# A change to a kernel

A Trainium2 kernel in raw Bass. Each change is traced through the code before it is run; then its result is given, and at the end why.

## The inputs

From the reference program:

~~~python
D_MODEL = 1024
BATCH = 1
SEQ = 256
DEPTH = 1
D_MIX = D_MODEL
SB_HEADS = 8
SB_HEAD_DIM = 64
SB_WIDTH = SB_HEADS * SB_HEAD_DIM
POOL_WINDOWS = (2, 4, 8, 16)
POOL_GROUPS = len(POOL_WINDOWS)
POOL_WIDTH = D_MIX - SB_WIDTH
POOL_GROUP_DIM = POOL_WIDTH // POOL_GROUPS
IN_PROJ_COLS = 3 * SB_WIDTH + POOL_WIDTH
Q_BLOCK = 128
N_MEM = 256
MEM_HEADS = 4
MEM_HEAD_DIM = D_MODEL // MEM_HEADS
N_EXPERTS = 32
TOP_K = 4
D_FF = D_MODEL
SWIGLU_LIMIT = 7.0
SWIGLU_ALPHA = 1.702
MOE_BLOCK = 128
RMS_EPS = 1e-5
PLE_DIM = 256
RMS_EPS_2 = 1e-6
A_HEAD_DIM = 64
A_HEADS = D_MODEL // 128
A_WIDTH = A_HEADS * A_HEAD_DIM
MOBA_BLOCK = 256
MOBA_TOPK = 3
Q_CHUNK = 16
REL_BUCKETS = 32
REL_MAX_EXACT = REL_BUCKETS // 2
REL_MAX_DIST = 128
B_HEAD_DIM = 64
B_HEADS = D_MODEL // 128
B_WIDTH = B_HEADS * B_HEAD_DIM
DECAY_RANK = 64
ICLR_RANK = 64
GN_EPS = 64e-5
A_COLS = 4 * A_WIDTH
RW_COLS = 4 * B_WIDTH + DECAY_RANK + ICLR_RANK
IN_COLS = A_COLS + RW_COLS + 2 * D_MODEL
def setup_inputs(seed=0):
    out = dict(first_inputs(seed))
    for name, value in second_inputs(seed + 1).items():
        if name != "x":
            out[name + "_2"] = value
    return out
def setup_inputs(seed=0):
    import zlib
    import numpy as np
    out = dict(_drawn_inputs(seed))
    spreads = {}
    factors = {'b_expert_in': 7.978, 'b_expert_out': 8.0, 'k_k_2': 3.45, 'ln_x_b_2': 4.35}
    for name, (base, spread) in spreads.items():
        noise = np.random.default_rng([zlib.crc32(name.encode()), seed]).standard_normal(out[name].shape)
        drawn = base * np.exp(spread * noise) if base else spread * noise
        out[name] = jnp.asarray(drawn.astype(out[name].dtype))
    for name, factor in factors.items():
        out[name] = (out[name] * factor).astype(out[name].dtype)
    return out
~~~

## The kernel

This version passes the check below. Parts that the changes do not touch are left out, as marked.

~~~python
import math
from contextlib import ExitStack
import numpy as np
import concourse.bass as bass
from concourse import mybir
D = 1024
S = 256
KT = D // 128
TH = S // 128
SLOTS = 12
SLOT = 2048
PRE_SLOTS = 4
N_EXP = 32
# ... lines 14 to 72 left out
    put("inv_count", np.tile(cnt.reshape(1, -1), (128, 1)))
    put("chunk_reset", np.tile((np.arange(1024) % L != 0)[None, :], (128, 1)))
    return c
def two_blocks(nc, a, out):
    f32, f32r, i32, u32 = mybir.dt.float32, mybir.dt.float32r, mybir.dt.int32, mybir.dt.uint32
    ALU, ACT = mybir.AluOpType, mybir.ActivationFunctionType
    AX = mybir.AxisListType.X
    ctx = ExitStack()
    with ctx:
        def sb(name, shape, dt=f32):
            return ctx.enter_context(nc.sbuf_tensor(name, shape, dt))
        ring = sb("ring", [128, SLOTS * SLOT])
        ring_at = nc.sbuf_base - 4 * SLOTS * SLOT
# ... lines 86 to 93 stand in the diff
        w_router = sb("w_router_sb", [128, KT, N_EXP])
        b_router = sb("b_router_sb", [1, N_EXP])
        stat = sb("stat", [128, 96])
        eps = sb("eps", [128, 4])
        mstat = sb("mstat", [128, 64])
        dec_end = sb("dec_end", [128, NSET])
        lora_w = sb("lora_w", [128, 512])
        rbias = sb("rbias", [33, HEADS])
        lg = sb("lg", [128, TH, N_EXP])
        top8 = sb("top8", [128, TH, 8])
        idx8 = sb("idx8", [128, TH, 8], u32)
        idxf = sb("idxf", [128, TH, 8])
        hot = sb("hot", [128, TH, 4, N_EXP])
        mask = sb("mask", [128, TH, N_EXP])
        gate = sb("gate", [128, TH, N_EXP + 1])
        slot_of = sb("slot_of", [128, TH, N_EXP + 1])
        ov_slot = sb("ov_slot", [128, TH])
        flag = sb("flag", [1, 1], i32)
        def buf(n, lo=0, hi=2048):
            return big[:, 2048 * n + lo:2048 * n + hi]
        def slot(n, lo=0, hi=SLOT):
            return ring[:, SLOT * n + lo:SLOT * n + hi]
        def split_buf(name, n):
            return nc.alloc_sbuf_tensor_at(name, [128, SLOT], f32r, offset=ring_at + 4 * SLOT * n)
# ... lines 118 to 121 left out
        W2_high, W2_rest = [[nc.alloc_sbuf_tensor_at(f"{n}{i}", [128, D], f32r, offset=ring_at + 4 * SLOT * sl + 4 * D * i)
                             for i in range(2)] for n, sl in (("w2_high", 6), ("w2_rest", 7))]
        uTH = split_buf("uT_high", 2)
        assert C_AT["inv_count"] == (C_COLS - 1024, C_COLS)
# ... lines 126 to 132 left out
        def tk(ap, t):
            return ap.rearrange("p (k t) -> p k t", t=t)
        ident, ones = C("ident"), C("ones")
        X, HN = tk(buf(0), D), tk(buf(1), D)
# ... lines 137 to 142 left out
        Z = tk(big[:, 5 * 2048:5 * 2048 + 3072], 384)
        SP = tk(big[:, 5 * 2048 + 3072:8 * 2048], 384)
        mem_rows = tk(buf(5), D)
        mkT, mv_rows = tk(buf(8), S), tk(buf(9), D)
        mqT = tk(buf(3), S)
        prob = tk(buf(5), S)
        probT = tk(buf(6), S)
        xT_e = buf(3, 0, 512).rearrange("p (b h c) -> p b h c", b=4, h=2)
        actT = buf(3, 512, 1024).rearrange("p (b h c) -> p b h c", b=4, h=2)
        y_e, gpT = buf(3, 1024, 1536), buf(3, 1536, 1792)
        g7, u7 = buf(4, 0, 512), buf(4, 512, 1024)
        sig, gu = buf(4, 1024, 1536), buf(4, 1536, 2048)
        act_e = buf(5, 0, 512)
# ... lines 156 to 165 stand in the diff
        qk2 = tk(buf(5), S)
        v2, za = tk(buf(6, 0, 1024), 512), tk(buf(6, 1024), S)
        lora, lora_d, lora_t = buf(7, 0, 256), buf(7, 256, 512), buf(7, 512, 768)
        z_sig = buf(7, 1024)
        p_rows, pT = tk(buf(8, 0, 512), 256), tk(buf(8, 512, 1024), S)
        gate_a, gate_b = tk(buf(1), S), tk(buf(2), S)
        prob2, prob2T = tk(ring[:, 0:3072], 384), tk(ring[:, 3072:6144], 384)
        ya = za
        rT, rw_k, rw_v, rw_z = buf(3, 0, 1024), buf(3, 1024), buf(4, 0, 1024), buf(4, 1024)
        sg, cum, dec, dec_inv, dec_prev, rate, kk, kk_sq = arr[:8]
        k2, kk_inv = arr[14:16]
        bon_in = buf(1, 0, 1024)
# ... lines 178 to 194 left out
        e_rows = tk(slot(0), D)
        yb = tk(yT, S)
        merged = tk(buf(5), S)
        pg_sig = tk(buf(5), D)
# ... lines 199 to 201 left out
        def sem(name):
            return ctx.enter_context(nc.semaphore(name))
        s_x_loaded = sem("s_x_loaded")
        s_mem_loaded = sem("s_mem_loaded")
        s_ring_used = sem("s_ring_used")
# ... lines 207 to 238 left out
        s_o_done = sem("s_o_done")
        s_logits_done = sem("s_logits_done")
# ... lines 241 to 248 left out
        s_b2_loaded = sem("s_b2_loaded")
# ... lines 250 to 305 left out
        s_p_loaded = sem("s_p_loaded")
# ... lines 307 to 309 left out
        s_norm_sq = sem("s_norm_sq")
        s_norm_std = sem("s_norm_std")
        s_norm_rstd = sem("s_norm_rstd")
        s_eps_set = sem("s_eps_set")
        s_z_copied = sem("s_z_copied")
        s_z_abs = sem("s_z_abs")
        s_z_ln = sem("s_z_ln")
        s_arg_ready = sem("s_arg_ready")
        s_mix_sq = sem("s_mix_sq")
        s_pool_scaled = sem("s_pool_scaled")
        s_mix_std = sem("s_mix_std")
        s_mix_rstd = sem("s_mix_rstd")
# ... lines 322 to 328 stand in the diff
        s_bias_read = sem("s_bias_read")
        s_sig_in = sem("s_sig_in")
        s_sig_out = sem("s_sig_out")
        s_lora_mix = sem("s_lora_mix")
        s_rw_mix = sem("s_rw_mix")
        s_za_sig = sem("s_za_sig")
        s_kk_sqrt = sem("s_kk_sqrt")
        s_kk_max = sem("s_kk_max")
        s_wkv_cum = sem("s_wkv_cum")
        s_wkv_exp = sem("s_wkv_exp")
        s_moba_max = sem("s_moba_max")
        s_moba_exp = sem("s_moba_exp")
# ... lines 341 to 351 left out
        s_slot_loaded = {i: sem(f"s_slot_loaded{i}") for i in (0, 1, 2, 3, 4, 5, 6, 8, 10)}
# ... lines 353 to 355 left out
        PRE = [rows_of(w, k, 2) for w in (w_in[:, 0:1024], w_in[:, 1024:], w_kv[:, 0:D], w_kv[:, D:], a["w_out"][0],
# ... lines 357 to 362 left out
                + [rows_of(wi2[:, R0:R0 + 2048], k) for k in range(8)]
                + [rows_of(wi2[:, c:c + 1024], k, 2) for c in (A0, A0 + 1024, G0, G0 + 1024) for k in (0, 2, 4, 6)]
                + [rows_of(a["p_a_2"][0], k, 2) for k in (0, 2)] + [rows_of(a["w_ple_up_2"][0], 0, 2)]
                + [rows_of(a["p_b_2"][0], k, 2) for k in (0, 2)]
                + [rows_of(a[n][0], k, 2) for n in ("w_out_2", "w_ple_gate_2") for k in (0, 2, 4, 6)])
        P_GA, P_GB, P_PA, P_UP, P_PB, P_OUT = 17, 21, 25, 27, 28, 30
        assert len(POST) == 38
        U_RW, U_QK, U_VZ, U_OUT, U_PG, U_END = 1, 17, 25, 33, 41, 49
        USED_RW, USED_QK, USED_VZ, USED_GA, USED_GB = 17, 25, 33, 37, 41
        USED_PA, USED_UP, USED_PB, USED_OUT, USED_PG = 43, 44, 46, 54, 62
        NPRE, PER = len(PRE), 6
        MOE_END = NPRE + PER * N_EXP
# ... lines 375 to 387 stand in the diff
            if n in (30, 31):
                sl = (3, 10)[n - 30]
                return sl, loads_before(sl) + 1
            sl = POST_SLOTS[n % 2]
            return sl, loads_before(sl) + n // 2 + (1 if n < 30 else 0)
        def unit_chunk(u):
            if u == 0:
                return 0, 0
            return (1 + (u - 1) // 2, (u - 1) % 2) if u < U_OUT else (P_OUT + (u - U_OUT) // 2, (u - U_OUT) % 2)
        def used_after(u):
            return u + 1 if u < U_OUT else u + 1 + P_OUT - P_GA
        def view(sl, ap):
            return tk(slot(sl, 0, ap.shape[1] * ap.shape[2]), ap.shape[2])
# ... lines 401 to 404 left out
        @block.sync
        def _(sp):
            for h in range(TH):
                sp.dma_start(X[:, h, :], a["x"][0, 128 * h:128 * h + 128, :]).then_inc(s_x_loaded, 16)
            for n, w in enumerate(PRE):
                if n == PRE_SLOTS:
                    for h in range(TH):
                        sp.dma_start(mem_rows[:, h, :], a["mem"][0, 128 * h:128 * h + 128, :]).then_inc(s_mem_loaded, 16)
                if n >= PRE_SLOTS:
                    sp.wait_ge(s_w_rest, n - PRE_SLOTS + 1)
                sp.dma_start(view(n % PRE_SLOTS, w), w).then_inc(s_slot_loaded[n % PRE_SLOTS], 16)
            def up_rows(e, j):
# ... lines 417 to 443 stand in the diff
                sp.wait_ge(s_ring_used, MOE_END)
                with sp.Fori(0, N_EXP) as e:
                    sp.wait_ge(s_ov_sc, e * (N_BLK - 1) + 1)
                    for j in range(PER):
                        sp.dma_start(pair_slots(j), up_rows(e, j) if j < 4 else down_rows(e, j)).then_inc(s_ov_loaded, 16)
                    sp.dma_start(b1_rows[0:33:32, :], b1[bass.ds(e, 1), :].rearrange("a (b n) -> (a b) n", b=2))\
                      .then_inc(s_ov_loaded, 16)
                sp.wait_ge(s_ov_sc, N_EXP * (N_BLK - 1) + 1)
            for n in POST_ORDER:
# ... lines 453 to 459 stand in the diff
                    sp.wait_ge(s_ring_used, MOE_END + USED_VZ + gone - P_GA + 1)
                else:
                    last = 0 if gone == 0 else 2 * gone if gone < P_GA else U_OUT + 2 * (gone - P_OUT) + 1
                    sp.wait_ge(s_w_rest, NPRE + last + 1)
                sp.dma_start(view(sl, w), w).then_inc(s_slot_loaded[sl], 16)
            for h in range(TH):
                sp.wait_ge(s_out_ready, h + 1)
                sp.dma_start(out[0, 128 * h:128 * h + 128, :], HN[:, h, :]).then_inc(s_out_written, 16)
            sp.wait_ge(s_out_written, 16 * TH)
        @block.tensor
        def _(pe):
            mm, transpose = nc.tensor.matmul, nc.tensor.transpose
            def pre_chunk(n):
                pe.wait_ge(s_w_rest, n + 1)
                return tk(W_high[n % 2][:, :], D), tk(W_rest[n % 2][:, :], D)
            def xT_tile(m, k):
                pe.wait_ge(s_t_rest, 4 * m + k // 2 + 1)
            def post_chunk(n):
                sl, loads = post_slot(n)
                pe.wait_ge(s_slot_loaded[sl], 16 * loads)
                return view(sl, POST[n])
            def transpose_rows(rows, bank):
                ps = banks(bank, 4, S)
                for k in range(KT):
                    for h in range(TH):
                        t = transpose(ps[:, k, 128 * h:128 * h + 128], rows[:, h, 128 * k:128 * k + 128], ident)
                    if k % 4 == 3:
                        t.then_inc(s_norm_tr, 1)
            def stay_busy(bank, n):
                for _ in range(n):
                    mm(PS[:, bank, 0:128], ident, ident, start=True, stop=True)
            def project_rows(bank, xT, k, w, first, last, n=2):
                for h in range(TH):
                    for c in range(n):
                        t = mm(PS[:, bank + n * h + c, :], xT[:, k, 128 * h:128 * h + 128],
                               w[:, 512 * c:512 * c + 512], start=first, stop=last)
# ... lines 496 to 508 left out
            def split_T(wH, wL, c, xH, xL, o, first, last):
                cs = slice(128 * c, 128 * c + 128)
                mm(o, wH[:, cs], xH, start=first, stop=False)
                mm(o, wH[:, cs], xL, start=False, stop=False)
                return mm(o, wL[:, cs], xH, start=False, stop=last)
            def split_rows(wH, wL, cs, xH, xL, o, first, last):
                mm(o, xH, wH[:, cs], start=first, stop=False)
# ... lines 516 to 548 left out
            for n in range(4):
                wH, wL = pre_chunk(C_VU + n)
                for i in range(2):
                    k = 2 * n + i
                    first, last = k == 0, k == KT - 1
                    for h in range(TH):
                        ts = slice(128 * h, 128 * h + 128)
                        split_rows(wH[:, i], wL[:, i], slice(0, 512), hT[0][:, k, ts], hT[1][:, k, ts], PS[:, h, :],
                                   first, last)
                    for j in range(4):
                        t = split_T(wH[:, i], wL[:, i], 4 + j, hT[0][:, k, :], hT[1][:, k, :], banks(2, 2, S)[:, j, :],
                                    first and j % 2 == 0, last and j % 2 == 1)
# ... lines 561 to 601 left out
            for h in range(TH):
                for g in range(4):
                    c = slice(128 * g, 128 * g + 128)
                    t = mm(PS[:, 2 + h, c], pooled[:, g, 128 * h:128 * h + 128], w_pool[:, c], start=g == 0, stop=g == 3)
# ... lines 606 to 640 left out
            for j in range(KT):
# ... lines 642 to 644 left out
                if j % 2 == 1:
                    t.then_inc(s_o_done, 1)
# ... lines 647 to 657 left out
            t.then_inc(s_logits_done, 1)
# ... lines 659 to 670 left out
                for h in range(TH):
                    for c in range(2):
                        t = mm(PS[CAP * c:CAP * c + CAP, 0, :], pick[:, h, :], HN[:, h, 512 * c:512 * c + 512],
                               start=h == 0, stop=h == 1)
                return t
            def turn_x():
                for b in range(4):
                    lo = 256 * (b // 2) + b % 2
                    t = transpose(PS[:, 3, 128 * b:128 * b + 128], x_e[:, lo:lo + 255:2], ident)
                return t
            def up_bias():
                for c in range(2):
# ... lines 683 to 690 stand in the diff
                            t = mm(PS[CAP * c:CAP * c + CAP, 2 + b, :], xT_e[:, 2 * (j % 2) + i, j // 2, :],
                                   w[:, i, D * b + 512 * c:D * b + 512 * c + 512], start=False, stop=j == 3 and i == 1)
                return t
            def turn_gpick():
                for h in range(TH):
                    t = transpose(PS[:, 1, 128 * h:128 * h + 128], gpick[:, h, :], ident)
                return t
            def turn_act():
# ... lines 699 to 706 stand in the diff
                               w[:, i, 512 * c:512 * c + 512], start=n + i == 0, stop=n + i == 4)
                return t
            def scatter():
                for h in range(TH):
                    for c in range(2):
                        t = mm(PS[:, 4 + 2 * h + c, :], gpT[CAP * c:CAP * c + CAP, 128 * h:128 * h + 128],
                               y_e[CAP * c:CAP * c + CAP, :], start=False, stop=True, skip_group_check=True)
                return t
            pe.wait_ge(s_pe_ready, 1)
            gather_rows().then_inc(s_gathered, 1)
# ... lines 717 to 732 stand in the diff
                               b2_all[0:N_EXP, 512 * c:512 * c + 512], start=True, stop=True)
                else:
                    pe.wait_ge(s_y_evac, e)
                    scatter().then_inc(s_scattered, 1)
                pe.wait_ge(s_gp_ready, e + 1)
                turn_gpick().then_inc(s_gpt_done, 1)
                pe.wait_ge(s_pe_ready, e + 2)
                gather_rows().then_inc(s_gathered, 1)
                pe.wait_ge(s_act_ready, e + 1)
                pe.wait_ge(s_gpt_evac, e + 1)
                turn_act().then_inc(s_actT_done, 1)
                pe.wait_ge(s_rows_got, e + 2)
# ... lines 745 to 755 stand in the diff
            over = pe.value_load(flag[0:1, 0:1], min_val=0, max_val=1)
            with pe.If(over > 0):
                NB = N_BLK - 1
                pe.wait_ge(s_xT_ready, N_EXP + 1)
                with pe.Fori(0, N_EXP) as e:
                    pe.wait_ge(s_ov_loaded, (e + 1) * (16 * (PER + 1)))
                    for b in range(NB):
                        pe.wait_ge(s_pe_ready, e * NB + (N_EXP + 1 + b + 1))
                        gather_rows().then_inc(s_gathered, 1)
                        turn_gpick().then_inc(s_gpt_done, 1)
                        pe.wait_ge(s_rows_got, e * NB + (N_EXP + 1 + b + 1))
                        turn_x().then_inc(s_x_turned, 1)
# ... lines 768 to 781 stand in the diff
            stay_busy(0, 32)
            transpose_halves(HN, 0, s_norm_rows, 13)
            stay_busy(5, 4)
            uT = tk(uTH[:, :], S), tk(uTL[:, :], S)
            def post_unit(u):
                pe.wait_ge(s_w_rest, NPRE + u + 1)
                return W2_high[u % 2][:, :], W2_rest[u % 2][:, :]
            def unit_T(u, k, bank, tiles=range(KT)):
                wH, wL = post_unit(u)
                for j in tiles:
                    t = split_T(wH, wL, j, uT[0][:, k, :], uT[1][:, k, :], banks(bank, 4, S)[:, j, :],
                                k == 0 and j % 2 == 0, k == KT - 1 and j % 2 == 1)
# ... lines 794 to 882 left out
                    elif bank_done is not None and k == tiles - 1 and j % 2 == 1:
                        t.then_inc(bank_done, 1)
            def gate_a_part(lo, hi):
                part(P_GA, lo, hi, HT, KT)
            def gate_b_part(lo, hi):
                part(P_GB, lo, hi, HT, KT)
            pe.wait_ge(s_norm_T, 3)
            pe.wait_ge(s_moba_read, 2)
            gate_a_part(0, 16)
            pe.wait_ge(s_a_evac, 2)
            pe.wait_ge(s_moba_p, 1)
            moba_turn(0)
# ... lines 895 to 901 stand in the diff
                for i, n in enumerate(sets):
                    for r in (0, HD):
                        t = mm(out[r:r + HD, i], lhs(n, r), rhs(n, r), start=True, stop=True)
                return t
            def of(x):
                if len(x.shape) == 3:
                    return lambda n, r: x[r:r + HD, :, L * n:L * n + L]
                v = tk(x, L)
                return lambda n, r: v[r:r + HD, n, :]
            def eye_block(n, r):
                return ident[r:r + HD, r:r + HD]
            def half_sets(hf):
# ... lines 914 to 1033 left out
        def _(act):
# ... lines 1035 to 1049 left out
            def half_root(n, h, eps_col, rows, scratch):
                fn(scratch, rows, ACT.Square, accum_out=stat[:, 2 * n + h:2 * n + h + 1]).then_inc(s_norm_sq, 1)
                act.wait_ge(s_norm_sq, 2 * n - 1 + h)
                fn(stat[:, 16 + 2 * n + h:17 + 2 * n + h], stat[:, 2 * n + h:2 * n + h + 1], ACT.Sqrt, scale=1.0 / D,
                   bias=eps[:, eps_col:eps_col + 1]).then_inc(s_norm_std, 1)
            def second_half(n):
                act.wait_ge(s_norm_rstd, 2 * n - 1)
                fn(HN[:, 1, :], X[:, 1, :], ACT.Copy, scale=stat[:, 33 + 2 * n:34 + 2 * n]).then_inc(s_norm_rows, 1)
            def evac_T(m, bank, dst, gain):
                act.wait_ge(s_norm_tr, 2 * m)
                for k in range(4, KT):
                    t = fn(dst[:, k, :], banks(bank, 4, S)[:, k, :], ACT.Copy, scale=P(gain, k) if gain else 1.0)
                t.then_inc(s_norm_T, 1)
            def split_w(n):
                act.wait_ge(s_slot_loaded[n % PRE_SLOTS], 16 * (n // PRE_SLOTS + 1))
                if n >= 2:
                    act.wait_ge(s_ring_used, n - 1)
                fn(W_high[n % 2][:, :], slot(n % PRE_SLOTS), ACT.Copy).then_inc(s_w_high, 1)
            def split_unit(u):
                n, half = unit_chunk(u)
                sl, loads = post_slot(n)
                act.wait_ge(s_slot_loaded[sl], 16 * loads)
                if u >= 2:
                    act.wait_ge(s_ring_used, MOE_END + used_after(u - 2))
                fn(W2_high[u % 2][:, :], slot(sl, D * half, D * half + D), ACT.Copy).then_inc(s_w_high, 1)
            def split_units(lo, hi):
                for u in range(lo, hi):
                    split_unit(u)
            def split_T(m, high, gain):
                ps, dst = banks(0, 4, S), tk(high[:, :], S)
                for k in range(0, KT, 2):
                    if k % 4 == 0:
                        act.wait_ge(s_norm_tr, 2 * m + k // 4 + 1)
                    if gain is None:
                        fn(dst[:, k:k + 2, :], ps[:, k:k + 2, :], ACT.Copy).then_inc(s_t_high, 1)
                        continue
                    fn(dst[:, k, :], ps[:, k, :], ACT.Copy, scale=P(gain, k))
                    fn(dst[:, k + 1, :], ps[:, k + 1, :], ACT.Copy, scale=P(gain, k + 1)).then_inc(s_t_high, 1)
# ... lines 1088 to 1092 left out
            for h in range(TH):
                fn(HN[:, h, :], X[:, h, :], ACT.Square, accum_out=stat[:, h:h + 1]).then_inc(s_norm_sq, 1)
                act.wait_ge(s_norm_sq, h + 1)
                fn(stat[:, 16 + h:17 + h], stat[:, h:h + 1], ACT.Sqrt, scale=1.0 / D, bias=eps[:, 0:1]).then_inc(s_norm_std, 1)
# ... lines 1097 to 1102 left out
            stats(1, [(mem_rows[:, h, :], HN[:, h, :]) for h in range(TH)], D, 0)
# ... lines 1104 to 1182 left out
            act.wait_ge(s_tr_p, 1)
            fn(probT[:, 0:4, :], banks(4, 2, S), ACT.Copy).then_inc(s_pT_evac, 1)
            for b in range(4):
                act.wait_ge(s_o_done, b + 1)
                fn(tk(HTH[:, :], S)[:, 2 * b:2 * b + 2, :], banks(b, 1, S), ACT.Copy).then_inc(s_t_high, 1)
            split_w(26)
            split_w(27)
            warm(ACT.Sqrt)
            for h in range(TH):
                act.wait_ge(s_x_new, 2 + h + 1)
                if h == 0:
                    act.wait_ge(s_norm_tr, 8)
# ... lines 1195 to 1203 stand in the diff
            t.then_inc(s_top_exp, 1)
            def silu_gate():
                return fn(sig, g7, ACT.Sigmoid, scale=1.702)
            def copy_rows():
                return fn(x_e, PS[:, 0, :], ACT.Copy)
            def copy_gpT():
                return fn(gpT, PS[:, 1, 0:256], ACT.Copy)
            def copy_actT():
                return fn(actT, PS[:, 1, :].rearrange("p (b h c) -> p b h c", b=4, h=2), ACT.Copy)
            def copy_y():
                return fn(y_e, PS[:, 0, :], ACT.Copy)
            act.wait_ge(s_gathered, 1)
            copy_rows().then_inc(s_rows_got, 1)
            with act.Fori(0, N_EXP) as e:
# ... lines 1218 to 1225 left out
                act.wait_ge(s_ring_used, e * PER + (NPRE + PER))
# ... lines 1227 to 1229 left out
            with act.If(over > 0):
                NB = N_BLK - 1
                with act.Fori(0, N_EXP * NB) as n:
# ... lines 1233 to 1238 left out
                    act.wait_ge(s_actT_done, n + (N_EXP + 1))
                    copy_actT().then_inc(s_actT_evac, 1)
                    act.wait_ge(s_ov_down, n + 1)
                    copy_y().then_inc(s_y_evac, 1)
            split_units(0, 2)
            warm(ACT.Sqrt)
            for n in (5, 6):
                for h in range(TH):
                    if n == 5:
                        act.wait_ge(s_x_new, 4 + h + 1)
                    else:
                        act.wait_ge(s_norm_rows, 11 + h)
# ... lines 1251 to 1256 stand in the diff
            fn(lora_t[0:64, :], lora[0:64, :], ACT.Tanh).then_inc(s_tanh_ready, 1)
            split_units(3, 18)
            act.wait_ge(s_ring_used, MOE_END + USED_RW)
            act.wait_ge(s_params_cols, 2)
            for j in range(16):
                t = fn(rwT[:, j, :], banks(0, 8, S)[:, j, :], ACT.Copy, scale=mu_keep[:, j:j + 1])
                if j % 2 == 1:
                    t.then_inc(s_rw_kept, 1)
                if j == 7:
                    split_unit(18)
            act.wait_ge(s_wl_done, 1)
            for j in range(4):
# ... lines 1269 to 1277 left out
            act.wait_ge(s_ring_used, MOE_END + USED_QK)
# ... lines 1279 to 1291 left out
            act.wait_ge(s_ring_used, MOE_END + USED_VZ)
# ... lines 1293 to 1304 left out
            act.wait_ge(s_ring_used, MOE_END + USED_GA)
            fn(gate_a, banks(0, 4, S), ACT.Sigmoid).then_inc(s_gate_evac, 1)
            act.wait_ge(s_ring_used, MOE_END + USED_GB)
# ... lines 1308 to 1312 left out
            act.wait_ge(s_ring_used, MOE_END + USED_UP)
# ... lines 1314 to 1319 left out
            for h in range(TH):
                if h == 0:
                    act.wait_ge(s_part_done, P_B_DONE + 3 + 1)
                else:
                    act.wait_ge(s_ring_used, MOE_END + USED_OUT)
# ... lines 1325 to 1329 left out
            for h in range(TH):
                if h == 0:
                    act.wait_ge(s_part_done, P_B_DONE + 3 + 2)
                else:
                    act.wait_ge(s_ring_used, MOE_END + USED_PG)
# ... lines 1335 to 1337 left out
        def _(pool):
# ... lines 1339 to 1350 left out
            pool.wait_ge(s_slot_loaded[1], 16)
            pool.dma_start(cst[:, 128:], a["consts"][:, 128:]).then_inc(s_late_loaded, 16)
            pool.dma_start(rbias[0:32, :], a["rel_bias_2"]).then_inc(s_rbias_ready, 16)
            pool.dma_start(w_pool[:, :].rearrange("p (g e) -> p g e", g=4), a["w_pool"][0].rearrange("g c e -> c g e"))\
                .then_inc(s_small_loaded, 16)
            pool.dma_start(scale_bc[:, :], a["pool_scale"][0].partition_broadcast(128)).then_inc(s_small_loaded, 16)
# ... lines 1357 to 1361 left out
            pool.wait_ge(s_late_loaded, 16)
            for g in range(4):
                src = u_T[:, g, :]
                for n in range(g + 1):
                    w, dst = 1 << n, win[n % 2]
                    nc.gpsimd.tensor_copy(dst[:, 0:w], src[:, 0:w])
                    step(nc.gpsimd.tensor_tensor(dst[:, w:], src[:, w:], src[:, 0:S - w], ALU.add))
                    src = dst
                step(nc.gpsimd.tensor_tensor(win[2], src, C("inv_count")[:, S * g:S * g + S], ALU.mult))
                nc.gpsimd.tensor_tensor(pooled[:, g, :], win[2], u_T[:, g, :], ALU.subtract).then_inc(s_pooled_ready, 1)
                pool.wait_ge(s_pooled_ready, g + 1)
            pool.wait_ge(s_frow_evac, 1)
# ... lines 1374 to 1380 stand in the diff
            pool.wait_ge(s_t_rest, 24)
            tt(HT, tk(uTH[:, :].bitcast(f32), S), tk(uTL[:, :].bitcast(f32), S), ALU.add).then_inc(s_norm_T, 1)
            pool.wait_ge(s_rw_mix, 4)
            step(tt(tk(kk, S), tk(rw_k, S), Pn("k_k_2", 4, S), ALU.mult))
            tt(kk_sq, kk, kk, ALU.mult).then_inc(s_kk_sq, 1)
            step(tt(tk(bon_in, S), tk(rT, S), Pn("r_k_2", 4, S), ALU.mult))
            pool.wait_ge(s_k2_ready, 1)
            tt(bon_in, bon_in, k2, ALU.mult).then_inc(s_bon_in, 1)
            pool.wait_ge(s_wkv_exp, 2)
            tt(rate, rate, dec_inv, ALU.mult).then_inc(s_wkv_T, 1)
            tt(kTl, k2, dec_inv, ALU.mult)
            pool.wait_ge(s_head_sums, 1)
# ... lines 1393 to 1402 left out
        def _(dve):
# ... lines 1404 to 1449 left out
            def split_units(lo, hi):
                for u in range(lo, hi):
                    n, half = unit_chunk(u)
                    dve.wait_ge(s_w_high, NPRE + u + 1)
                    v.tensor_tensor(W2_rest[u % 2][:, :], slot(post_slot(n)[0], D * half, D * half + D),
# ... lines 1455 to 1486 left out
            def softplus(g):
                z, sp = Z[:, 4 * g:4 * g + 4, :], SP[:, 4 * g:4 * g + 4, :]
# ... lines 1489 to 1491 left out
                step(v.scalar_tensor_tensor(sp, z, 0.0, sp, ALU.max, ALU.add))
                for c in diag:
                    t = v.tensor_tensor(sp[:, :, c], sp[:, :, c], causal, ALU.mult)
# ... lines 1495 to 1515 left out
            for h in range(TH):
                v.tensor_tensor(HN[:, h, 512:], PS[:, 2 + h, :], scale_bc[:, :], ALU.mult).then_inc(s_pool_scaled, 1)
# ... lines 1518 to 1558 left out
            dve.wait_ge(s_ring_used, NPRE)
# ... lines 1560 to 1563 left out
            dve.wait_ge(s_logits_done, 1)
# ... lines 1565 to 1620 left out
            v.tensor_copy(gT[0:N_EXP, :], PS[0:N_EXP, 2, 0:256]).then_inc(s_gT_evac, 1)
            dve.wait_ge(s_x_turned, 1)
            copy_xT().then_inc(s_xT_ready, 1)
            with dve.Fori(0, N_EXP) as e:
                dve.wait_ge(s_gathered, e + 1)
                set_pick(lambda h: slot_of[:, h, bass.ds(e + 1, 1)]).then_inc(s_pe_ready, 1)
                dve.wait_ge(s_ring_used, e * PER + (NPRE + 4))
# ... lines 1628 to 1640 left out
            with v.If(over > 0):
                NB = N_BLK - 1
                dve.wait_ge(s_scattered, N_EXP)
                with dve.Fori(0, N_EXP) as e:
# ... lines 1645 to 1651 left out
                        set_pick(lambda h: ov_slot[:, h:h + 1])
                        set_gpick(lambda h: ov_slot[:, h:h + 1], e).then_inc(s_pe_ready, 1)
                        dve.wait_ge(s_x_turned, e * NB + (N_EXP + 1 + b + 1))
                        copy_xT().then_inc(s_xT_ready, 1)
                        dve.wait_ge(s_ov_up, e * NB + (b + 1))
                        clip_gate().then_inc(s_sig_in, 1)
                        clip_up().then_inc(s_gu_free, 1)
                        dve.wait_ge(s_gu_free, e * NB + (N_EXP + 1 + b + 1))
                        up_gate().then_inc(s_gu_made, 1)
                        dve.wait_ge(s_gu_made, e * NB + (N_EXP + b + 1))
                        dve.wait_ge(s_sig_out, e * NB + (N_EXP + b + 1))
                        activate().then_inc(s_act_ready, 1)
                dve.wait_ge(s_ov_sc, N_EXP * NB + 1)
# ... lines 1665 to 1671 stand in the diff
                    .then_inc(s_norm_rows, 1)
            norm_rows(6)
            split_units(0, 2)
            split_T(5, uTH, uTL, "g_pre_2")
            split_units(2, 3)
            dve.wait_ge(s_ring_used, MOE_END + 1)
            v.tensor_copy(lora, PS[:, 4, 0:256]).then_inc(s_lora_evac, 1)
            dve.wait_ge(s_lora_evac, 1)
            v.tensor_tensor(lora_d[:, 1:], lora[:, 0:S - 1], lora[:, 1:], ALU.subtract)
            step(v.tensor_scalar(lora_d[:, 0:1], lora[:, 0:1], -1.0, None, ALU.mult))
            v.scalar_tensor_tensor(lora, lora_d, P("mu_shift_2", 16), lora, ALU.mult, ALU.add).then_inc(s_lora_mix, 1)
            split_units(3, 18)
# ... lines 1684 to 1701 left out
            dve.wait_ge(s_ring_used, MOE_END + USED_QK)
# ... lines 1703 to 1745 left out
            dve.wait_ge(s_ring_used, MOE_END + USED_VZ)
# ... lines 1747 to 1825 left out
            dve.wait_ge(s_ring_used, MOE_END + USED_PA)
# ... lines 1827 to 1845 left out
                                ALU.subtract).then_inc(s_t_rest, 1)
            for b in range(4):
                ks = slice(2 * b, 2 * b + 2)
                if b < 3:
                    dve.wait_ge(s_part_done, P_B_DONE + b + 1)
                else:
                    dve.wait_ge(s_ring_used, MOE_END + USED_PB)
                step(v.tensor_tensor(gate_b[:, ks, :], gate_b[:, ks, :], banks(b, 1, S), ALU.mult))
                v.tensor_tensor(merged[:, ks, :], gate_a[:, ks, :], gate_b[:, ks, :], ALU.add).then_inc(s_merged_ready, 1)
                if b:
                    merge_rest(b - 1)
            merge_rest(3)
# ... lines 1858 to 1863 stand in the diff
                    .then_inc(s_h2_ready, 1)
            split_units(42, 43)
            split_T(7, uTH, uTL, None)
            split_units(43, U_END)
            for h in range(TH):
                dve.wait_ge(s_pg_sig, h + 1)
                dve.wait_ge(s_h2_ready, 2)
                dve.wait_ge(s_e_evac, 1)
                step(v.tensor_tensor(HN[:, h, :], pg_sig[:, h, :], e_rows[:, h, :], ALU.mult))
                v.tensor_tensor(HN[:, h, :], HN[:, h, :], X[:, h, :], ALU.add).then_inc(s_out_ready, 1)
_INS = ["x", "mem", "w_in", "w_pool", "pool_scale", "w_out", "w_mem_q", "w_mem_kv", "w_mem_o", "w_router", "b_router",
        "w_expert_in", "b_expert_in", "w_expert_out", "b_expert_out", "g_final", "p_2", "w_in_2", "rel_bias_2",
        "w_up_2", "a_up_2", "p_a_2", "p_b_2", "w_out_2", "g_post_2", "w_ple_up_2", "w_ple_gate_2"]
def kernel(**inputs):
# ... lines 1878 to 1892 left out
    out = nc.dram_tensor("out_0_dram", (1, S, D), _mybir.dt.float32, kind="ExternalOutput").ap()
# ... lines 1894 to 1896 left out
~~~

## The check

Each version is built for the chip and then run in the instruction-level simulator with its race detector on. The run must end, and the outputs must be finite and agree with the reference within bounds. A version can fail by a data race, a semaphore race, a deadlock, NaN or inf, wrong values, a read of memory that it has not written, or a refusal by the build. The simulator fills memory that was never written with NaN and refuses most reads of bytes that still belong to an earlier tile.

## Change 1, to the kernel above

~~~diff
--- before.py
+++ after.py
@@ -86,8 +86,8 @@
         big = sb("big", [128, 10 * 2048])
         cst = sb("cst", [128, C_COLS])
         cst_at = nc.sbuf_base - 4 * C_COLS
-        w_pool = sb("w_pool_sb", [128, 512])
-        scale_bc = sb("scale_bc", [128, 512])
+        wide_row = sb("wide_row", [128, 1024])
+        w_pool, scale_bc = wide_row[:, 0:512], wide_row[:, 512:]
         mu_keep = sb("mu_keep", [128, 16])
         par_rows = sb("par_rows", [128, 128])
         par = sb("par", [128, 128])
@@ -156,10 +156,10 @@
         pick = tk(buf(5, 512, 640), CAP)
         gpick = tk(buf(5, 640, 896), 128)
         x_e = buf(5, 1024, 1536)
-        b2_all, gT = buf(6, 0, 1024), buf(6, 1024, 1280)
+        b2_all, gT = buf(2, 0, 1024), buf(2, 1024, 1280)
         b1_rows = C("inv_count")
         frow = buf(2, 0, 512)
-        g_final, g_post = buf(8, 0, 1024), buf(8, 1024, 2048)
+        g_final, g_post = wide_row[:, :], buf(8, 1024, 2048)
         bias = buf(9).rearrange("p (h b s) -> p h b s", h=HEADS, b=2)
         arr = [slot(s, lo, lo + 1024) for s in (8, 9, 10, 11, 0, 1, 2, 3) for lo in (0, 1024)]
         rwT = tk(big[:, 3 * 2048:5 * 2048], S)
@@ -322,7 +322,7 @@
         s_x_new = sem("s_x_new")
         s_score_max = sem("s_score_max")
         s_p_exp = sem("s_p_exp")
-        s_g_loaded = sem("s_g_loaded")
+        s_pair7_loaded = sem("s_pair7_loaded")
         s_top_ready = sem("s_top_ready")
         s_top_exp = sem("s_top_exp")
         s_bias_written = sem("s_bias_written")
@@ -375,13 +375,22 @@
         assert 2 * PER == SLOTS and NPRE % PRE_SLOTS == 0
         POST_SLOTS = (4, 5)
         def pair_slots(j):
+            if j >= PER:
+                return big[:, 2 * SLOT * (j - 3):2 * SLOT * (j - 2)]
             return ring[:, 2 * SLOT * j:2 * SLOT * (j + 1)]
+        PAIRS, TURN = 8, 4
+        s_pair_loaded = [s_slot_loaded[i] for i in (0, 2, 4, 6, 8, 10, 5)] + [s_pair7_loaded]
+        PAIR_LOADS = PER * N_EXP // PAIRS
+        assert PER * TURN % PAIRS == 0 and N_EXP % TURN == 0
+        def pair_of_expert(u, j):
+            r = PER * u + j
+            return r % PAIRS, r // PAIRS
         def pre_loads(sl):
             return NPRE // PRE_SLOTS if sl < PRE_SLOTS else 0
         def loads_before(sl):
-            return pre_loads(sl) + (N_EXP if sl % 2 == 0 else 0)
-        def pair_loads(j):
-            return pre_loads(2 * j)
+            return pre_loads(sl) + (PAIR_LOADS if sl % 2 == 0 or sl == 5 else 0)
+        def pair_turn(t, p, n):
+            return t * (16 * PER * TURN // PAIRS) + 16 * ((pre_loads(2 * p) if p < PER else 0) + n + 1)
         POST_ORDER = [n for n in range(len(POST)) if n not in (29, 30, 31)]
         POST_ORDER[29:29] = [30, 31, 29]
         def post_slot(n):
@@ -417,27 +426,38 @@
                 return w1[bass.ds(e, 1), 256 * j:256 * j + 256, :].rearrange("a (p i) n -> p (a i n)", i=2)
             def down_rows(e, j):
                 return w2[bass.ds(e, 1), 512 * (j - 4):512 * (j - 4) + 512, :].rearrange("a (p i) n -> p (a i n)", i=4)
-            def load_pair(e, j):
-                sp.dma_start(pair_slots(j), up_rows(e, j) if j < 4 else down_rows(e, j)).then_inc(s_slot_loaded[2 * j], 16)
+            def load_pair(e, u, j):
+                p = pair_of_expert(u, j)[0]
+                sp.dma_start(pair_slots(p), up_rows(e, j) if j < 4 else down_rows(e, j)).then_inc(s_pair_loaded[p], 16)
             def load_bias(e):
                 sp.dma_start(b1_rows[0:33:32, :], b1[bass.ds(e, 1), :].rearrange("a (b n) -> (a b) n", b=2))\
                   .then_inc(s_b1_loaded, 16)
             sp.wait_ge(s_pooled_ready, 4)
             load_bias(0)
             sp.wait_ge(s_ring_used, C_OUT)
-            load_pair(0, 2)
+            load_pair(0, 0, 2)
+            sp.wait_ge(s_o_done, 4)
+            for j in range(2):
+                load_pair(1, 1, j)
             for j in range(2):
                 sp.wait_ge(s_w_rest, NPRE - PRE_SLOTS + 2 * j + 2)
-                load_pair(0, j)
+                load_pair(0, 0, j)
             sp.wait_ge(s_ring_used, NPRE)
             for j in range(3, PER):
-                load_pair(0, j)
-            with sp.Fori(1, N_EXP) as e:
-                for j in range(PER):
-                    sp.wait_ge(s_ring_used, e * PER + (NPRE + j - PER + 1))
-                    load_pair(e, j)
-                    if j == 0:
+                load_pair(0, 0, j)
+            def load_expert(t, u, skip=0):
+                e = t * TURN + u
+                for j in range(skip, PER):
+                    sp.wait_ge(s_ring_used, t * (PER * TURN) + (NPRE + PER * u + j - PAIRS + 1))
+                    load_pair(e, u, j)
+                    if j == 2:
                         load_bias(e)
+            load_expert(0, 1, PAIRS - PER)
+            for u in range(2, TURN):
+                load_expert(0, u)
+            with sp.Fori(1, N_EXP // TURN) as t:
+                for u in range(TURN):
+                    load_expert(t, u)
             sp.wait_ge(s_flag_ready, 1)
             over = sp.value_load(flag[0:1, 0:1], min_val=0, max_val=1)
             with sp.If(over > 0):
@@ -453,7 +473,7 @@
                 sl, w = post_slot(n)[0], POST[n]
                 gone = n - 4 if n in (32, 33) else n - 2
                 if n < 2:
-                    sp.wait_ge(s_ring_used, MOE_END - PER + sl // 2 + 1)
+                    sp.wait_ge(s_ring_used, MOE_END - PAIRS + sl // 2 + 1)
                 elif n in (30, 31):
                     sp.wait_ge(s_y_psum, NCH)
                 elif P_GA <= gone < P_OUT:
@@ -683,8 +703,8 @@
                     for b in range(2):
                         mm(PS[CAP * c:CAP * c + CAP, 2 + b, :], ones[32 * b:32 * b + 1, 0:CAP],
                            b1_rows[32 * b:32 * b + 1, 512 * c:512 * c + 512], start=True, stop=False)
-            def up(j):
-                w = tk(pair_slots(j), 2 * D)
+            def up(j, p):
+                w = tk(pair_slots(p), 2 * D)
                 for i in range(2):
                     for b in range(2):
                         for c in range(2):
@@ -699,8 +719,8 @@
                 for i in range(4):
                     t = transpose(PS[:, 1, 128 * i:128 * i + 128], act_e[:, i:512:4], ident)
                 return t
-            def down(n):
-                w = tk(pair_slots(4 + n), D)
+            def down(n, p):
+                w = tk(pair_slots(p), D)
                 for i in range(4):
                     for c in range(2):
                         t = mm(PS[CAP * c:CAP * c + CAP, 0, :], actT[:, i, n, :],
@@ -717,16 +737,18 @@
             pe.wait_ge(s_gT_evac, 1)
             pe.wait_ge(s_rows_got, 1)
             turn_x().then_inc(s_x_turned, 1)
-            def expert_products(e, first=False):
+            def expert_products(t, u, first=False):
+                e = t * TURN + u
                 pe.wait_ge(s_xT_ready, e + 1)
                 pe.wait_ge(s_gu_free, e + 1)
                 pe.wait_ge(s_b1_loaded, (e + 1) * 16)
                 up_bias()
                 for j in range(4):
-                    pe.wait_ge(s_slot_loaded[2 * j], (e + (pair_loads(j) + 1)) * 16)
-                    up(j).then_inc(s_ring_used, 1)
+                    p, n = pair_of_expert(u, j)
+                    pe.wait_ge(s_pair_loaded[p], pair_turn(t, p, n))
+                    up(j, p).then_inc(s_ring_used, 1)
                 if first:
-                    pe.wait_ge(s_b2_loaded, 16)
+                    pe.wait_ge(s_b2_loaded, 32)
                     for h in range(TH):
                         for c in range(2):
                             mm(PS[:, 4 + 2 * h + c, :], gT[0:N_EXP, 128 * h:128 * h + 128],
@@ -745,11 +767,14 @@
                 turn_x().then_inc(s_x_turned, 1)
                 pe.wait_ge(s_actT_evac, e + 1)
                 for n in range(2):
-                    pe.wait_ge(s_slot_loaded[8 + 2 * n], (e + (pair_loads(4 + n) + 1)) * 16)
-                    down(n).then_inc(s_ring_used, 1)
-            expert_products(0, first=True)
-            with pe.Fori(1, N_EXP) as e:
-                expert_products(e)
+                    p, k = pair_of_expert(u, 4 + n)
+                    pe.wait_ge(s_pair_loaded[p], pair_turn(t, p, k))
+                    down(n, p).then_inc(s_ring_used, 1)
+            for u in range(TURN):
+                expert_products(0, u, u == 0)
+            with pe.Fori(1, N_EXP // TURN) as t:
+                for u in range(TURN):
+                    expert_products(t, u)
             pe.wait_ge(s_y_evac, N_EXP)
             scatter().then_inc(s_scattered, 1)
             pe.wait_ge(s_flag_ready, 1)
@@ -768,14 +793,14 @@
                         pe.wait_ge(s_xT_ready, e * NB + (N_EXP + 1 + b + 1))
                         up_bias()
                         for j in range(4):
-                            t = up(j)
+                            t = up(j, j)
                         t.then_inc(s_ov_up, 1)
                         pe.wait_ge(s_gpt_evac, e * NB + (N_EXP + b + 1))
                         pe.wait_ge(s_act_ready, e * NB + (N_EXP + b + 1))
                         turn_act().then_inc(s_actT_done, 1)
                         pe.wait_ge(s_actT_evac, e * NB + (N_EXP + b + 1))
                         for n in range(2):
-                            t = down(n)
+                            t = down(n, 4 + n)
                         t.then_inc(s_ov_down, 1)
                         pe.wait_ge(s_y_evac, e * NB + (N_EXP + b + 1))
                         scatter().then_inc(s_ov_sc, 1)
@@ -895,7 +920,7 @@
             gate_a_part(16, 32)
             pe.wait_ge(s_moba_pT, 2)
             pe.wait_ge(s_moba_p, 2)
-            pe.wait_ge(s_p_loaded, 16)
+            pe.wait_ge(s_p_loaded, 32)
             moba_turn(1)
             gate_a_part(32, 40)
             def pair_product(out, sets, lhs, rhs):
@@ -1195,9 +1220,9 @@
                 half_root(4, h, 0, X[:, h, :], HN[:, h, :])
             second_half(4)
             evac_T(5, 4, HT, "g_ffn")
+            act.dma_start(g_final, a["g_final"].partition_broadcast(128)).then_inc(s_b2_loaded, 16)
+            act.wait_ge(s_logits_done, 1)
             act.dma_start(b2_all[0:N_EXP, :], a["b_expert_out"][0]).then_inc(s_b2_loaded, 16)
-            act.dma_start(g_final, a["g_final"].partition_broadcast(128)).then_inc(s_g_loaded, 16)
-            act.dma_start(g_post, a["g_post_2"][0].partition_broadcast(128)).then_inc(s_g_loaded, 16)
             act.wait_ge(s_top_ready, 1)
             for h in range(TH):
                 t = fn(lg[:, h, :], lg[:, h, :], ACT.Exp, bias=stat[:, 60 + h:61 + h])
@@ -1251,6 +1276,7 @@
                     half_root(n, h, n - 5, X[:, h, :], HN[:, h, :])
             second_half(6)
             act.dma_start(p_rows, a["p_2"][0, 0].rearrange("(h p) n -> p h n", p=128)).then_inc(s_p_loaded, 16)
+            act.dma_start(g_post, a["g_post_2"][0].partition_broadcast(128)).then_inc(s_p_loaded, 16)
             split_T(5, uTH, "g_pre_2")
             split_unit(2)
             act.wait_ge(s_lora_mix, 1)
@@ -1374,7 +1400,7 @@
             pool.dma_start(bias_dram[:, :, 0:512], frow[0:HEADS, :].unsqueeze(1).to_broadcast([HEADS, 128, 512]))\
                 .then_inc(s_bias_written, 16)
             pool.wait_ge(s_bias_written, 16)
-            pool.wait_ge(s_o_done, 4)
+            pool.wait_ge(s_ring_used, MOE_END)
             for b in range(2):
                 pool.dma_start(bias[:, :, b, :], bias_view(255 - 128 * b)).then_inc(s_bias_read, 16)
             tt = nc.gpsimd.tensor_tensor
@@ -1665,7 +1691,7 @@
             dve.wait_ge(s_scattered, N_EXP)
             for h in range(TH):
                 add_residual(4, h)
-            dve.wait_ge(s_g_loaded, 32)
+            dve.wait_ge(s_b2_loaded, 32)
             for h in range(TH):
                 half_rstd(5, h)
                 v.scalar_tensor_tensor(X[:, h, :], X[:, h, :], stat[:, 42 + h:43 + h], g_final, ALU.mult, ALU.mult)\
@@ -1858,6 +1884,7 @@
             split_units(35, 42)
             for h in range(TH):
                 dve.wait_ge(s_norm_sq, 13 + h)
+                dve.wait_ge(s_p_loaded, 32)
                 step(v.tensor_tensor(HN[:, h, :], rows_half(4, h), g_post, ALU.mult))
                 half_rstd(7, h)
                 v.scalar_tensor_tensor(X[:, h, :], HN[:, h, :], stat[:, 46 + h:47 + h], X[:, h, :], ALU.mult, ALU.add)\
~~~

### Trace

1. Hunks in order.
- `w_pool` and `scale_bc` become halves of one tensor `wide_row` [128, 1024].
- `b2_all`, `gT` move from buf 6 to buf 2; `g_final` moves from buf 8 onto `wide_row`.
- `s_g_loaded` goes; `s_pair7_loaded` comes.
- Pairs 6 and 7 are added, on `big`; new load counts and pair semaphores.
- SP loads run in turns of four experts, `load_bias` moves to j == 2, and the first POST wait changes.
- PE: `up(j, p)`, `down(n, p)`, turn-based waits, `s_b2_loaded` 32, overflow calls, `s_p_loaded` 32.
- ACT: `g_final` and `b2_all` loads, a new `s_logits_done` wait, and `g_post` loaded late.
- Pool: `bias` load waits for `MOE_END`.
- DVE: two changed or added load waits.

2. Shared row. Both halves are [128, 512] APs, so `w_pool[:, :].rearrange(...)` keeps its shape. `cst_at` is taken before the allocation, and the bytes are equal in total. `g_final` overwrites the row from ACT's queue. By then ACT has passed `act.wait_ge(s_x_new, 2 + h + 1)`. DVE scaled with `scale_bc` from `PS[:, 2 + h, :]` long before in its order, and those PSUM values come from the PE reads of `w_pool`. ACT is behind both readers. DVE reads `g_final` only after `s_b2_loaded` 32.

3. Does `s_b2_loaded` count well? Two DMAs add 16 each, and both waits ask for 32, the full total, so no partial mix can pass. The Trainium skill says that only the full count tells that all data has landed, and here 32 needs all of both.

4. Buf 2. `b2_all` takes rows 0:32, columns 0:1024, and `gT` columns 1024:1280, which are disjoint. ACT waits `s_logits_done` before issuing `b2_all`; DVE waits the same semaphore before the `gT` copy. The place of `HT` is left out, but that wait fits an `HT` in buf 2, read by the logits product. Does the wait hang? Logits need `evac_T(5, 4, HT, ...)`, already issued above on ACT, so no cycle.

`frow = buf(2, 0, 512)` is also there, read by Pool's DMA to `bias_dram`. Only Pool's wait on `s_bias_written` is printed. If `HT` is in buf 2, its columns are rewritten before logits, so that order had to hold before `b2_all`. The line that orders frow's read against it is left out; this stays a small doubt.

5. Pair addresses. `big[:, 2 * SLOT * (j - 3):2 * SLOT * (j - 2)]` gives for j = 6 columns 12288:16384, bufs 6 and 7, and for j = 7 columns 16384:20480, bufs 8 and 9, the end of `big` exactly. Each is [128, 4096] f32, as the ring pairs are, so `tk(pair_slots(p), 2 * D)` and `tk(..., D)` work.

6. Are bufs 6 to 9 free at the first load? SP waits `s_o_done` 4. `probT` (6), `mkT` (8) and `mv_rows` (9) are operands of PE products up to the o products, whose fourth increment comes last in PE order. `SP` scratch is older. `HTH`, `W_high` and `W_rest` are declared in omitted lines. The old code loaded `bias` into buf 9 at the same `s_o_done` 4. The remaining declarations touching buf 7 are omitted; the printed ones (`lora`, `z_sig`) are second-block names.

The wait also sits between PRE loads and pairs 0 and 1. All PRE DMAs have been issued, and the o products need nothing later from SP, so it cannot block itself.

7. Pair indices. u = 0: r 0..5, pairs 0..5, n 0. u = 1: r 6..11, pairs 6, 7, 0, 1, 2, 3. u = 2: 12..17, pairs 4..7, 0, 1. u = 3: 18..23, pairs 2..7, n 2. Each pair has three loads a turn, and 8 turns give 24 = `PAIR_LOADS`.

`pair_turn`: per turn 16·24/8 = 48. Pair 0 at t 0, n 0 asks 16·(pre + 1); at u 1, j 2, n 1, 16·(pre + 2). Pair 7 at t 7, u 3, j 5: 336 + 48 = 384 = 16·24. Right at both ends.

8. Reuse waits. Load number g = 24t + 6u + j waits `NPRE + g - 7`, so use g - 8 is complete. First: t 0, u 1, j 2, g 8, waits NPRE + 1, `up(0)` of expert 0. Middle: t 4, u 0, j 0, g 96, waits NPRE + 89, use 88, whose pair is 0. Last: g 191 waits NPRE + 184, use 183, pair 7. PE increments once for each up and down in that order. Every load of a pair follows the PE wait on its previous load, so no two loads of one semaphore are in flight.

9. Does the move of `load_bias` overwrite rows still read? For expert e its value is NPRE + 6e - 5, so `up(0)` of e - 1 is done, which follows `up_bias` on PE. The old j == 0 wait had the same number. `skip` is 2, so expert 1 still meets j == 2. Experts 1 to 31 get one load each.

10. Register arithmetic: `e = t * TURN + u` reaches 7·4 + 3 = 31, inside 32. Multiply and add of a loop value in waits are forms already used; with t = 0 all are Python integers. `first` is true only for expert 0, and expert 1 takes the scatter branch with `s_y_evac` 1, as before.

11. POST. `s_slot_loaded[5]` now carries 24 pair-6 loads, and `loads_before(5)` adds 24; slot 3 gets none and slot 10 gets 24. The first POST loads hit slots 4 and 5: the wait is MOE_END - 8 + 2 + 1 = MOE_END - 5. Pair 2's last use is g 186, count NPRE + 187 = MOE_END - 5. Equal. `W2_high` in slot 6 is written by ACT after its own loop waited `e * PER + (NPRE + PER)` at e 31, which is MOE_END. Overflow uses pairs 0..5, `up(j, j)` and `down(n, 4 + n)`, after MOE_END.

12. `g_post` in buf 8, 1024:2048 and `p_rows` in 0:512: pair 7's last reader is `down(1)` of expert 31, before ACT's MOE_END wait, so both DMAs come later. PE and DVE both wait 32, the whole. `pT` at 512:1024 does not meet either.

13. `bias` now waits MOE_END, past every pair-7 read. Its users wait on `s_bias_read` in omitted lines; its printed role is in the second block. Pool's remaining work is the second block too, so nothing before MOE_END waits on Pool's late part.

14. Weighing: counts, reuse and lifetimes agree throughout. The riskiest new access is SP's early load of experts' pairs 6 and 7 over bufs 6 to 9, closed by `sp.wait_ge(s_o_done, 4)`. Leftover doubts are the omitted holders of buf 7 and the order of `frow` against `b2_all`; if either were wrong, a data race would be the failure. The forecast is a pass.

Verdict before the run: it passes the check (chance of passing: 82 in 100).

### Result

The version failed with a semaphore race.

~~~text
SemaphoreRace: PE (I-2676) waits for semaphore $252 s_slot_loaded5 >= 384, which can be met by SP (I-390) (incremented it to 384) and also by SP (I-467) (incremented it to 400): on hardware the wait may pass after either.
~~~

## Trying a fix

PE's wait for `s_slot_loaded5 >= 384` is pair 6's last: `pair_turn` at t = 7, n = 2 gives 7·48 + 48. SP's 24th pair-6 load (I-390) makes 384; the next increment, to 400 (I-467), is `POST[1]` into slot 5. The new entry 5 in `s_pair_loaded` makes both share the semaphore. The POST wait, MOE_END - 5, covers pair 2's bytes after use 186, but pair 6 is awaited and read at use 190, counted MOE_END - 1. The increment to 400 is therefore ordered neither after PE's wait nor after the counted load. A repair can supply that order. The message numbers `s_slot_loaded5` $252; entries 6, 8 and 10 follow, likely filling all 256, so delaying `POST[1]` is safer than another semaphore. `POST[0]` already follows pair 2's last wait.

~~~diff
--- before.py
+++ after.py
@@ -474,5 +474,5 @@
                 gone = n - 4 if n in (32, 33) else n - 2
                 if n < 2:
-                    sp.wait_ge(s_ring_used, MOE_END - PAIRS + sl // 2 + 1)
+                    sp.wait_ge(s_ring_used, MOE_END - PAIRS + (sl // 2, 6)[n] + 1)
                 elif n in (30, 31):
                     sp.wait_ge(s_y_psum, NCH)
~~~

For `POST[1]` the wait becomes MOE_END - 1, which PE reaches only after its 384 wait and the pair-6 product; the increment to 400 then follows both. `POST[0]` keeps MOE_END - 5. PE's last products need no later SP load, so no cycle arises, and counts and space stay unchanged. The main risk is a hidden second fault: buf 2's move beside `frow`, or a left-out holder of bufs 6 to 9. A pass is likelier. Chance of passing: 82 in 100.

The patched version passed the check.

The run confirms that, with `POST[1]` held until MOE_END - 1, the race report is gone and the outputs agree; the patched version was not run on a chip. The patch cures the fault: the later increment now follows PE's last pair-6 wait. It gives up overlap of `POST[1]` with uses 187 to 190. Two remarks guessed at left-out lines: the full 256 semaphores and the hidden buffer holders.

## Why change 1 failed

The deciding rule is that an increment which a wait does not count, and which could stand in for one that it counts, is safe only if it is ordered after the wait or after the increments counted. The Trainium skill's DMA page gives the chip's reason: engines finish independently, so two DMAs in flight on one semaphore can fill each other's count. PE could read unlanded weights. Before the change, no pair used an odd slot's semaphore.

The trace in hindsight. Step 11 met the place and stopped short. It noted that `s_slot_loaded[5]` "now carries 24 pair-6 loads", then tested MOE_END - 5 only against pair 2, whose bytes slots 4 and 5 overlay. Pair 6 lives in `big`, so freeing pair 2's bytes says nothing about pair 6's semaphore. Step 7's own list leads to the missing number (u 3, r 22, so g = 190).

Step 8 claimed that "no two loads of one semaphore are in flight". That covers only loads made by `load_pair`; the POST load on the same semaphore was never set beside it. Step 14's "counts, reuse and lifetimes agree throughout" inherits the error.

The `frow` doubt of step 4 concerns lines that the repair leaves alone, and the patched version ran without a report there.

To carry over. When a change lends a semaphore to a new stream of DMAs, list every increment on it and check, for each wait, that every increment which it does not count is ordered after that wait or after the increments which it counts. A gate that frees the destination bytes does not by itself prove that, if the semaphore belongs to a different buffer.
